# A change to a kernel

A Trainium2 kernel in raw Bass. Each change is traced through the code before it is run; then its result is given, and at the end why.

## The inputs

From the reference program:

~~~python
D_MODEL = 1024
BATCH = 1
SEQ = 1024
DEPTH = 1
HEAD_DIM = 64
SWA_Q_HEADS = 8
SWA_KV_HEADS = 2
SWA_GROUP = SWA_Q_HEADS // SWA_KV_HEADS
WINDOW = 128
SWA_BLOCK = 128
DIFF_HEADS = 4
DIFF_QBLOCK = 128
ROPE_THETA = 10000.0
N_EXPERTS = 32
TOP_K = 4
D_FF = D_MODEL
SWIGLU_LIMIT = 7.0
SWIGLU_ALPHA = 1.702
MOE_BLOCK = 128
RMS_EPS = 1e-5
SWA_Q_W = SWA_Q_HEADS * HEAD_DIM
SWA_KV_W = SWA_KV_HEADS * HEAD_DIM
DIFF_QK_W = DIFF_HEADS * 2 * HEAD_DIM
DIFF_V_W = DIFF_HEADS * 2 * HEAD_DIM
IN_SPLITS = (SWA_Q_W, SWA_KV_W, SWA_KV_W, DIFF_QK_W, DIFF_QK_W, DIFF_V_W, D_MODEL, D_MODEL)
IN_WIDTH = sum(IN_SPLITS)
kernel_name = "hybrid_swa_sink_diffattn_gated_moe"
_drawn_inputs = setup_inputs
def setup_inputs(seed: int = 0) -> dict:
    key = jax.random.key(seed)
    ks = jax.random.split(key, 22)
    n = lambda k, shape, s: jax.random.normal(k, shape, jnp.float32) * s
    L, D, E, F = DEPTH, D_MODEL, N_EXPERTS, D_FF
    return {
        "x": n(ks[0], (BATCH, SEQ, D), 1.0),
        "attn_norm_g": 1.0 + n(ks[1], (L, D), 0.01),
        "w_in": n(ks[2], (L, D, IN_WIDTH), D ** -0.5),
        "b_in": n(ks[3], (L, IN_WIDTH), 0.02),
        "swa_sinks": n(ks[4], (L, SWA_Q_HEADS), 0.5),
        "diff_lambda_q1": n(ks[5], (L, HEAD_DIM), 0.1),
        "diff_lambda_k1": n(ks[6], (L, HEAD_DIM), 0.1),
        "diff_lambda_q2": n(ks[7], (L, HEAD_DIM), 0.1),
        "diff_lambda_k2": n(ks[8], (L, HEAD_DIM), 0.1),
        "diff_subln_g": 1.0 + n(ks[9], (L, 2 * HEAD_DIM), 0.01),
        "w_swa_out": n(ks[10], (L, SWA_Q_W, D), SWA_Q_W ** -0.5),
        "w_diff_out": n(ks[11], (L, DIFF_V_W, D), DIFF_V_W ** -0.5),
        "w_o": n(ks[12], (L, D, D), D ** -0.5),
        "ffn_norm_g": 1.0 + n(ks[13], (L, D), 0.01),
        "router_w": n(ks[14], (L, D, E), D ** -0.5),
        "router_b": n(ks[15], (L, E), 0.01),
        "w1": n(ks[16], (L, E, D, 2 * F), D ** -0.5),
        "b1": n(ks[17], (L, E, 2 * F), 0.01),
        "w2": n(ks[18], (L, E, F, D), F ** -0.5),
        "b2": n(ks[19], (L, E, D), 0.01),
        "final_norm_g": 1.0 + n(ks[20], (D,), 0.01),
    }
def setup_inputs(seed=0):
    import zlib
    import numpy as np
    out = dict(_drawn_inputs(seed))
    spreads = {}
    factors = {'swa_sinks': 7.391,
     'diff_lambda_q1': 29.08,
     'diff_subln_g': 7.894,
     'b1': 8.0,
     'b2': 46.537,
     'final_norm_g': 200.0,
     'ffn_norm_g': 2.922,
     'router_b': 8.872}
    for name, (base, spread) in spreads.items():
        noise = np.random.default_rng([zlib.crc32(name.encode()), seed]).standard_normal(out[name].shape)
        drawn = base * np.exp(spread * noise) if base else spread * noise
        out[name] = __import__('jax').numpy.asarray(drawn.astype(out[name].dtype))
    for name, factor in factors.items():
        out[name] = (out[name] * factor).astype(out[name].dtype)
    return out
~~~

## The kernel

This version passes the check below. Parts that the changes do not touch are left out, as marked.

~~~python
import numpy as np
from contextlib import ExitStack
import concourse.bass as bass
from concourse import mybir
F32 = mybir.dt.float32
BF16 = mybir.dt.bfloat16
I32 = mybir.dt.int32
U32 = mybir.dt.uint32
ALU = mybir.AluOpType
ACT = mybir.ActivationFunctionType
AX = mybir.AxisListType
P = 128
D = 1024
S = 1024
NT = S // P
KD = D // P
HD = 64
SWA_HEADS, SWA_KV = 8, 2
DIFF_HEADS = 4
NEXP, TOPK = 32, 4
FF = 1024
EPS = 1e-5
ATT_SCALE = HD ** -0.5
LAM_INIT = 0.8 - 0.6
NEG = -1.0e30
C_QA, C_KA, C_VA, C_QB, C_KB, C_VB, C_GA, C_GB, C_END = 0, 512, 640, 768, 1280, 1792, 2304, 3328, 4352
NCAT = C_GA
CHUNKS = [(C_QA, 512), (C_KA, 256), (C_QB, 512), (C_KB, 512), (C_VB, 512)]
TURNED_CHUNKS = 4
# ... lines 30 to 36 stand in the diff
    causal = np.where(k <= q, 0.0, NEG).astype(np.float32)
    before = np.where(k > q, 0.0, NEG).astype(np.float32)
    pos = np.arange(S, dtype=np.float32)
    inv = np.float32(10000.0) ** (-np.arange(0, HD, 2, dtype=np.float32) / np.float32(HD))
    ang = (pos[:, None] * inv[None, :].astype(np.float32)).astype(np.float32)
    c, s = np.cos(ang).astype(np.float32), np.sin(ang).astype(np.float32)
    cos = np.concatenate([c, c], 1).reshape(NT, P, HD).transpose(1, 0, 2).reshape(P, NT * HD)
    sin = np.concatenate([-s, s], 1).reshape(NT, P, HD).transpose(1, 0, 2).reshape(P, NT * HD)
    return np.ascontiguousarray(np.concatenate([ident, before, causal], 1)), np.ascontiguousarray(np.concatenate([cos, sin], 1))
def units_before(kind, u):
    return sum(1 for x in UNITS[:u] if x[0] == kind)
def exps_before(u):
    return 2 * u + units_before("swa", u)
def low_turns(u):
    return u + units_before("swa", u)
def high_turns(u):
    return sum((2 if i else 0) if kind == "swa" else (1 if i > 3 else 0) for kind, i, _ in UNITS[:u])
SLABS = [(d, 0) for d in range(AHEAD)] + [(d, 1) for d in range(AHEAD)] + [(d, br) for d in range(AHEAD, KD) for br in range(2)]
SLOT_OF = [(n + 2, 1) if n < 2 else (n, 2) if n < 4 else (n % 4, n // 4 + 2 * (n % 4 // 2)) for n in range(len(SLABS))]
def gates_of(m):
    return [1] if m // 2 < AHEAD else [0, 1]
def gates_before(m, br):
    return sum(len(gates_of(x)) for x in range(m)) + gates_of(m).index(br)
def keys_of(unit):
    kind, i, _ = unit
    if kind == "diff":
        return list(range(i + 1))
    return [i - 1, i] if i else [0]
def program(nc, a):
    with ExitStack() as kept:
        tabs_s = kept.enter_context(nc.sbuf_tensor("tabs_s", [P, 3 * P], F32))
        reg_h = kept.enter_context(nc.sbuf_tensor("reg_h", [P, 8192], F32))
        reg_r = kept.enter_context(nc.sbuf_tensor("reg_r", [P, 3 * 8192], F32))
# ... lines 70 to 72 left out
def attention_half(nc, a, tabs_s, reg_h, reg_r, x_back):
# ... lines 74 to 77 left out
    with ctx:
        def sb(name, shape, dt=F32):
            return ctx.enter_context(nc.sbuf_tensor(name, shape, dt))
        def sem(name):
            return ctx.enter_context(nc.semaphore(name))
        pair = [ctx.enter_context(nc.psum_tensor(f"pair{i}", [P, 1024], F32)) for i in range(2)]
        bank = [pair[i // 2][:, 512 * (i % 2):512 * (i % 2 + 1)] for i in range(4)]
        bank += [ctx.enter_context(nc.psum_tensor(f"bank{i}", [P, 512], F32))[:, :] for i in range(4, 8)]
        ident, causal, band = tabs_s[:, 0:P], tabs_s[:, 2 * P:3 * P], tabs_s[:, P:3 * P]
# ... lines 87 to 98 left out
        lamv = sb("lamv", [P, 4 * HD])
        early = sb("early", [P, D + NCAT + 2 * NT * HD])
        g1_b = early[:, 0:D]
        bias_b = early[:, D:D + NCAT]
        cos_s = early[:, D + NCAT:D + NCAT + NT * HD].rearrange("p (t d) -> p t d", t=NT)
        sin_s = early[:, D + NCAT + NT * HD:].rearrange("p (t d) -> p t d", t=NT)
        reg_qa = sb("reg_qa", [P, 4096])
        reg_qb = sb("reg_qb", [P, 4096])
        reg_ka = sb("reg_ka", [P, 2048])
        reg_p = reg_r[:, 0:8192]
        reg_w = reg_r[:, 8192:16384]
        reg_kv = reg_r[:, 16384:]
        reg_g = sb("reg_g", [P, 2048])
        hT = reg_h[:, :].rearrange("p (k n) -> p k n", k=KD)
        x2 = reg_h[:, :].rearrange("p (t n) -> p t n", t=NT)
        qaT = reg_qa[:, :].rearrange("p (j n) -> p j n", j=4)
        qbT = reg_qb[:, :].rearrange("p (j n) -> p j n", j=4)
        kaT = reg_ka[:, 0:1024]
        va = reg_ka[:, 1024:2048].rearrange("p (t e) -> p t e", t=NT)
        kbT = reg_kv[:, 0:4096].rearrange("p (j n) -> p j n", j=4)
        vb = reg_kv[:, 4096:8192].rearrange("p (t e) -> p t e", t=NT)
        wo_s = reg_kv.rearrange("p (k n) -> p k n", k=KD)
        wch = [reg_w[:, i * 4096:(i + 1) * 4096] for i in range(2)]
        obn = reg_w[:, 4096:8192].rearrange("p (t j e) -> p t j e", t=NT, j=4)
        mixT = reg_w.rearrange("p (k n) -> p k n", k=KD)
        xin = [reg_p[:, i * 1024:(i + 1) * 1024] for i in range(2)]
        hn = [reg_p[:, 2048 + i * 1024:2048 + (i + 1) * 1024] for i in range(2)]
        junk = reg_p[:, 4096:5120]
        biased = [reg_p[:, 5120 + i * 512:5120 + (i + 1) * 512] for i in range(2)]
        roped = [reg_p[:, 6144 + i * 512:6144 + (i + 1) * 512] for i in range(2)]
        rot = [reg_p[:, 7168 + i * 512:7168 + (i + 1) * 512] for i in range(2)]
        probs = [[reg_p[:, (2 * b + c) * 1024:(2 * b + c + 1) * 1024] for c in range(2)] for b in range(2)]
        pT = [reg_p[:, 4096 + b * 1024:4096 + (b + 1) * 1024] for b in range(2)]
        junk_o = reg_p[:, 6144:6144 + P]
        w_sd = reg_p.rearrange("p (a j n) -> p a j n", a=2, j=4)
# ... lines 134 to 140 stand in the diff
        rms_ready = sem("rms_ready")
        h_ready = sem("h_ready")
        h_turned = sem("h_turned")
        hT_act, hT_dve = sem("hT_act"), sem("hT_dve")
        w_in_s = [sem("w_in0"), sem("w_in1")]
        proj_done, proj_taken = sem("proj_done"), sem("proj_taken")
# ... lines 147 to 152 stand in the diff
        pv_ready, o_taken = sem("pv_ready"), sem("o_taken")
        fill_done, fill_taken = sem("fill_done"), sem("fill_taken")
        subln_rms, scale_ready = sem("subln_rms"), sem("scale_ready")
        o_turned, obT_ready = sem("o_turned"), sem("obT_ready")
        wsd_in, wo_in = sem("wsd_in"), sem("wo_in")
        gw_in = [sem(f"gw_in{i}") for i in range(4)]
        gate_ready, gate_sig, y_ready, mix_done = sem("gate_ready"), sem("gate_sig"), sem("y_ready"), sem("mix_done")
        def gate_bank(m, br):
            return bank[br + 6 * (m % 2)]
        x_d = a["x"][0].rearrange("(t p) n -> t p n", p=P)
        w_in_d = a["w_in"][0].rearrange("(k p) n -> p k n", p=P)
        N_FIRST, N_ROPE, N_LATE = 2 * 16, 2 * 16, 10 * 16
        NPROJ = len(CHUNKS) * NT
        block = ctx.enter_context(nc.Block())
        @block.sync
        def _(sp):
            sp.dma_start(xin[0], x_d[0]).then_inc(x_in[0], 16)
            sp.dma_start(g1_b, a["attn_norm_g"][0].partition_broadcast(P)).then_inc(first_in, 16)
            sp.dma_start(tabs_s[:, :], tabs_d).then_inc(first_in, 16)
            sp.dma_start(xin[1], x_d[1]).then_inc(x_in[1], 16)
            def load_chunk(c):
                at, n = CHUNKS[c]
                if c >= 2:
                    sp.wait_ge(proj_done, NT * (c - 1))
                sp.dma_start(wch[c % 2][:, 0:8 * n].rearrange("p (k n) -> p k n", k=KD),
                             w_in_d[:, :, at:at + n]).then_inc(w_in_s[c % 2], 16)
            load_chunk(0)
            for t in range(2, NT):
                sp.wait_ge(h_ready, t - 1)
                sp.dma_start(xin[t % 2], x_d[t]).then_inc(x_in[t % 2], 16)
                if t == 3:
                    sp.dma_start(early[:, D + NCAT:], rope_d).then_inc(rope_in, 16)
                    sp.dma_start(bias_b, a["b_in"][0, 0:NCAT].partition_broadcast(P)).then_inc(rope_in, 16)
            load_chunk(1)
            for n, name in enumerate(("diff_lambda_q1", "diff_lambda_k1", "diff_lambda_q2", "diff_lambda_k2")):
                sp.dma_start(lamv[:, n * HD:(n + 1) * HD], a[name][0].partition_broadcast(P)).then_inc(late_in, 16)
# ... lines 189 to 194 left out
                                 a["b_in"][0, C_GA + 512 * n:C_GA + 512 * (n + 1)].rearrange("(k p) -> p k", p=P)).then_inc(late_in, 16)
            for c in range(2, len(CHUNKS)):
                load_chunk(c)
            w_ga_gb = [a["w_in"][0, :, at:at + D].rearrange("(k p) n -> p k n", p=P) for at in (C_GA, C_GB)]
            def load_gate(n):
                d, br = SLABS[n]
                slot, _ = SLOT_OF[n]
                sp.dma_start(ring[slot].rearrange("p (k n) -> p k n", k=KD),
                             w_ga_gb[br][:, :, d * P:(d + 1) * P]).then_inc(gw_in[slot], 16)
            load_gate(0)
            load_gate(1)
            for n in (2, 3):
                sp.wait_ge(fill_done, 2 * (n - 1))
                load_gate(n)
            sp.wait_ge(pv_ready, UNITS.index(("swa", NT - 1, 0)) + 1)
            load_gate(4)
            load_gate(5)
            for n in (6, 7):
                sp.wait_ge(fill_done, 2 * (n - 3))
                load_gate(n)
            w_swa = a["w_swa_out"][0].rearrange("(g j d) n -> g d j n", g=2, j=4)
            sp.wait_ge(pv_ready, NU)
            for g in range(2):
                sp.dma_start(w_sd[64 * g:64 * g + 64, 0, :, :], w_swa[g]).then_inc(wsd_in, 16)
            sp.dma_start(w_sd[:, 1, :, :], a["w_diff_out"][0].rearrange("(j p) n -> p j n", p=P)).then_inc(wsd_in, 16)
            sp.dma_start(wo_s, a["w_o"][0].rearrange("(k p) n -> p k n", p=P)).then_inc(wo_in, 16)
            for n in range(8, len(SLABS)):
                d, br = SLABS[n - 4]
                sp.wait_ge(gate_ready, gates_before(2 * d + 1, br) + 1)
                load_gate(n)
            sp.wait_ge(gate_ready, gates_before(2 * KD - 1, 1) + 1)
            for t in range(NT):
# ... lines 227 to 239 stand in the diff
        @block.scalar
        def _(act):
            def norm_rms(t):
                act.wait_ge(x_in[t % 2], 16 * (t // 2 + 1))
                act.activation(junk, xin[t % 2], ACT.Square, accum_out=ss1[:, t:t + 1])
                act.drain()
                act.activation(rms1[:, t:t + 1], ss1[:, t:t + 1], ACT.Sqrt, bias=eps_c, scale=1.0 / D).then_inc(rms_ready, 1)
            def store_h(t):
                act.wait_ge(h_turned, 2 * t + 1)
                act.activation(hT[:, 0:4, t * P:(t + 1) * P], bank[4 + 2 * (t % 2)][:, :].rearrange("p (k n) -> p k n", k=4),
                               ACT.Copy).then_inc(hT_act, 1)
            act.wait_ge(lam_dot, 1)
            def store_qk(n):
                c, t = divmod(n, NT)
                act.wait_ge(rope_turned, n + 1)
                b = bank[2 + n % 2]
                blk = slice(t * P, (t + 1) * P)
                if c == 1:
                    act.activation(kaT[:, blk], b[:, 0:P], ACT.Copy).then_inc(qk_stored, 1)
                else:
                    dst = {0: qaT, 2: qbT, 3: kbT}[c]
                    act.activation(dst[:, :, blk], b[:, :].rearrange("p (j n) -> p j n", j=4), ACT.Copy).then_inc(qk_stored, 1)
            for t in range(NT + 1):
                if t < NT:
                    norm_rms(t)
                if t >= 1:
                    store_h(t - 1)
                if t >= 3:
                    store_qk(t - 3)
            for n in range(NT - 2, TURNED_CHUNKS * NT):
                store_qk(n)
            act.wait_ge(lam_dot, 3)
            act.activation(lam_e, lam_s, ACT.Exp).then_inc(lam_exp, 1)
            def exps(u):
                kind, i, j = UNITS[u]
                n = len(keys_of(UNITS[u])) * P
                for c in range(2):
                    act.wait_ge(max_ready, 2 * u + c + 1)
                    if c == 0 and u >= 2:
                        act.wait_ge(low_turned, low_turns(u - 1))
                        act.wait_ge(high_turned, high_turns(u - 1))
                    if kind == "swa":
                        for h in range(4):
                            at = 4 * c + h
                            ins = act.activation(probs[u % 2][c][:, h * n:(h + 1) * n], pair[c][:, h * n:(h + 1) * n], ACT.Exp,
                                                 bias=nm8[:, at:at + 1], scale=ATT_SCALE, accum_out=ls8[:, at:at + 1])
                        ins.then_inc(exp_ready, 1)
                    else:
                        s = 2 * (u % 2) + c
                        act.activation(probs[u % 2][c][:, 0:n], pair[c][:, 0:n], ACT.Exp, bias=nm[:, s:s + 1],
                                       scale=ATT_SCALE, accum_out=lsum[:, s:s + 1]).then_inc(exp_ready, 1)
                if kind == "swa":
                    act.wait_ge(sinks_ready, i + 1)
                    act.activation(se8, sk8, ACT.Exp).then_inc(exp_ready, 1)
            def store_p(u):
                kind, i, j = UNITS[u]
                if kind == "swa":
                    for c in range(2):
                        act.wait_ge(low_turned, low_turns(u) + c + 1)
                        act.activation(pT_s[c][:, 0:512], bank[4][:, :], ACT.Copy).then_inc(pT_act, 1)
                    return
                w = min(len(keys_of(UNITS[u])) * P, 512)
                act.wait_ge(low_turned, low_turns(u) + 1)
                if u >= 2:
                    act.wait_ge(pv_ready, u - 1)
# ... lines 305 to 318 stand in the diff
                act.activation(mixT[:, d, half * 512:(half + 1) * 512], bank[7], ACT.Copy).then_inc(fill_taken, 1)
            act.wait_ge(late_in, N_LATE)
            filled = [sum(FILLS[:u]) // KD for u in range(NU + 1)]
            for u in range(NU + 2):
                if 1 <= u <= NU and filled[u] > filled[u - 1]:
# ... lines 324 to 329 stand in the diff
                    finish(u - 2)
            act.drain()
            act.activation(rmsb, ssb, ACT.Sqrt, bias=eps_c, scale=1.0 / (2 * HD)).then_inc(subln_rms, 1)
            for i in range(NT):
                act.wait_ge(o_turned, i + 1)
                act.activation(qbT[:, :, i * P:(i + 1) * P], bank[4 + i % 2].rearrange("p (j q) -> p j q", j=4),
                               ACT.Copy, scale=sub_c).then_inc(obT_ready, 1)
            for m in range(2 * KD):
                d, half = m // 2, m % 2
                for br in range(2):
                    if br in gates_of(m):
                        act.wait_ge(gate_ready, gates_before(m, br) + 1)
                        src = gate_bank(m, br)
                    else:
                        act.wait_ge(fill_taken, m + 1)
                        src = mixT[:, d, half * 512:(half + 1) * 512]
                    if m >= 2:
                        act.wait_ge(mix_done, m - 1)
                    act.activation(sg[m % 2][br], src, ACT.Sigmoid,
                                   bias=gate_bias[:, 8 * br + d:8 * br + d + 1]).then_inc(gate_sig, 1)
        @block.vector
        def _(dve):
            dve.memset(eps_c, EPS).then_inc(lam_dot, 1)
            def norm(t):
                dve.wait_ge(rms_ready, t + 1)
                dve.reciprocal(rstd1[:, t:t + 1], rms1[:, t:t + 1])
                dve.drain()
                if t >= 2:
                    dve.wait_ge(h_turned, 2 * (t - 1))
                dve.scalar_tensor_tensor(out=hn[t % 2], in0=xin[t % 2], scalar=rstd1[:, t:t + 1], in1=g1_b,
                                         op0=ALU.mult, op1=ALU.mult).then_inc(h_ready, 1)
            def store_h(t):
# ... lines 362 to 364 left out
            def bias_and_rope(n):
# ... lines 366 to 371 left out
                if c == 4:
                    dve.tensor_tensor(vb[:, t, :], b[:, :], bias_b[:, at:at + w], ALU.add).then_inc(proj_taken, 1)
# ... lines 374 to 378 left out
                dve.tensor_tensor(x[:, 0:w], b[:, 0:w], bias_b[:, at:at + w], ALU.add).then_inc(proj_taken, 1)
                dve.drain()
                heads = w // HD
# ... lines 382 to 385 left out
                for h in range(2):
                    dve.tensor_tensor(rv[:, :, h, :], xv[:, :, 1 - h, :],
                                      sv[:, h, :].unsqueeze(1).to_broadcast([P, heads, HD // 2]), ALU.mult)
                dve.drain()
                dve.tensor_tensor(x[:, 0:w].rearrange("p (h e) -> p h e", h=heads), x[:, 0:w].rearrange("p (h e) -> p h e", h=heads),
                                  cos_s[:, t, :].unsqueeze(1).to_broadcast([P, heads, HD]), ALU.mult)
# ... lines 392 to 408 left out
            for n in range(NT - 1, NPROJ):
                bias_and_rope(n)
            dve.wait_ge(late_in, N_LATE)
            for n in range(2):
                dve.tensor_tensor_reduce(junk_o[:, n * HD:(n + 1) * HD], lamv[:, 2 * n * HD:(2 * n + 1) * HD],
                                         lamv[:, (2 * n + 1) * HD:(2 * n + 2) * HD], 1.0, 0.0, ALU.mult, ALU.add,
                                         lam_s[:, n:n + 1]).then_inc(lam_dot, 1)
            dve.tensor_scalar(neg_sinks, sinks, -1.0, None, ALU.mult)
            dve.tensor_scalar(sub_c, sub_c, 1.0 - LAM_INIT, None, ALU.mult)
# ... lines 418 to 421 left out
            def maxima(u):
                kind, i, j = UNITS[u]
                n = len(keys_of(UNITS[u])) * P
                for c in range(2):
                    dve.wait_ge(score_ready, 2 * u + c + 1)
                    if kind == "swa":
# ... lines 428 to 432 left out
                        dve.scalar_tensor_tensor(out=nm8[:, 4 * c:4 * c + 4], in0=mx8[:, 4 * c:4 * c + 4], scalar=-ATT_SCALE,
                                                 in1=neg_sinks[:, 4 * c:4 * c + 4], op0=ALU.mult, op1=ALU.min).then_inc(max_ready, 1)
# ... lines 435 to 441 left out
                    if n > P:
                        dve.tensor_scalar(nm[:, s:s + 1], mx[:, s:s + 1], coef[:, c:c + 1], -ATT_SCALE, ALU.max, ALU.mult).then_inc(max_ready, 1)
                    else:
                        dve.tensor_scalar(nm[:, s:s + 1], mx[:, s:s + 1], -ATT_SCALE, None, ALU.mult).then_inc(max_ready, 1)
                if kind == "swa":
                    dve.drain()
                    dve.tensor_tensor(sk8, sinks, nm8, ALU.add).then_inc(sinks_ready, 1)
            def mix(u):
                kind, i, j = UNITS[u]
                n = len(keys_of(UNITS[u])) * P
                dve.wait_ge(exp_ready, exps_before(u + 1))
                if kind == "swa":
                    dve.tensor_tensor(ls8, ls8, se8, ALU.add)
                    dve.drain()
                    if i:
                        dve.wait_ge(diag_ready, 2 * i)
                    dve.reciprocal(r8, ls8).then_inc(r_ready, 1)
                    return
                s = 2 * (u % 2)
                r = rinv[:, 2 * (u % 4):2 * (u % 4) + 2]
                dve.reciprocal(r, lsum[:, s:s + 2])
                dve.drain()
                dve.scalar_tensor_tensor(out=mix_c[:, u % 2:u % 2 + 1], in0=lsum[:, s:s + 1], scalar=neg_lam, in1=r[:, 1:2],
                                         op0=ALU.mult, op1=ALU.mult)
                dve.drain()
                pr = probs[u % 2]
                dve.scalar_tensor_tensor(out=pr[0][:, 0:n], in0=pr[1][:, 0:n], scalar=mix_c[:, u % 2:u % 2 + 1], in1=pr[0][:, 0:n],
                                         op0=ALU.mult, op1=ALU.add).then_inc(mix_ready, 1)
            def store_p(u):
                kind, i, j = UNITS[u]
                n = len(keys_of(UNITS[u])) * P
                if kind == "swa" and i:
                    for c in range(2):
                        dve.wait_ge(high_turned, high_turns(u) + c + 1)
                        dve.tensor_copy(pT_s[c][:, 512:1024], bank[5][:, :]).then_inc(pT_dve, 1)
                elif kind == "diff" and n > 512:
                    dve.wait_ge(high_turned, high_turns(u) + 1)
# ... lines 479 to 489 stand in the diff
            dve.reciprocal(rstdb, rmsb)
            dve.drain()
            for i in range(NT):
                if i >= 2:
                    dve.wait_ge(o_turned, i - 1)
                dve.tensor_tensor(diag[i % 2], ident.unsqueeze(1).to_broadcast([P, 4, P]),
                                  rstdb[:, 4 * i:4 * i + 4].unsqueeze(2).to_broadcast([P, 4, P]), ALU.mult).then_inc(scale_ready, 1)
            for m in range(2 * KD):
                d, half = m // 2, m % 2
                for br in range(2):
                    dve.wait_ge(gate_sig, 2 * m + br + 1)
                    dve.wait_ge(y_ready, 2 * m + br + 1)
                    g = sg[m % 2][br]
                    ins = dve.tensor_tensor(g, g, bank[2 + br + 2 * (m % 2)], ALU.mult)
                dve.drain()
                dve.tensor_tensor(mixT[:, d, half * 512:(half + 1) * 512], sg[m % 2][0], sg[m % 2][1], ALU.add).then_inc(mix_done, 1)
        @block.tensor
        def _(pe):
            pe.wait_ge(first_in, N_FIRST)
            def turn_h(t):
                pe.wait_ge(h_ready, t + 1)
                for half in range(2):
                    if t >= 2:
                        pe.wait_ge(hT_act if half == 0 else hT_dve, t - 1)
                    for k in range(4):
                        ins = pe.transpose(bank[4 + 2 * (t % 2) + half][:, k * P:(k + 1) * P],
                                           hn[t % 2][:, (4 * half + k) * P:(4 * half + k + 1) * P], ident)
                    ins.then_inc(h_turned, 1)
            def project(n):
                c, t = divmod(n, NT)
                w = CHUNKS[c][1]
                if t == 0:
                    pe.wait_ge(w_in_s[c % 2], 16 * (c // 2 + 1))
                if n >= 2:
                    pe.wait_ge(proj_taken, n - 1)
# ... lines 525 to 531 left out
            def turn_rope(n):
                c, t = divmod(n, NT)
                if c >= TURNED_CHUNKS:
                    return
                pe.wait_ge(rope_ready, n + 1)
                if n >= 2:
                    pe.wait_ge(qk_stored, n - 1)
                for j in range(1 if c == 1 else 4):
                    ins = pe.transpose(bank[2 + n % 2][:, j * P:(j + 1) * P], roped[n % 2][:, j * P:(j + 1) * P], ident)
                ins.then_inc(rope_turned, 1)
            for t in range(NT):
                turn_h(t)
                if t >= 1:
                    project(t - 1)
                if t >= 2:
                    turn_rope(t - 2)
            for n in range(NT - 1, NPROJ):
                project(n)
                turn_rope(n - 1)
            turn_rope(NPROJ - 1)
            def scores(u):
                kind, i, j = UNITS[u]
                keys = keys_of(UNITS[u])
                k0, n = keys[0] * P, len(keys) * P
                if kind == "swa":
                    for c in range(2):
                        if u >= 1:
                            pe.wait_ge(exp_ready, exps_before(u - 1) + c + 1)
                    for h in range(4):
                        for c in range(2):
                            ins = pe.matmul(pair[c][:, h * n:(h + 1) * n], qaT[64 * c:64 * c + 64, h, i * P:(i + 1) * P],
                                            kaT[64 * c:64 * c + 64, k0:k0 + n], start=True, stop=True)
                            if h == 3:
                                ins.then_inc(score_ready, 1)
                    return
# ... lines 567 to 597 stand in the diff
                    ins = pe.transpose(bank[4 + m // 4][:, (m % 4) * P:(m % 4 + 1) * P],
                                       probs[u % 2][0][:, m * P:(m + 1) * P], ident)
                    if m == min(n, 4) - 1:
                        ins.then_inc(low_turned, 1)
                    elif m == n - 1:
                        ins.then_inc(high_turned, 1)
            def product(u):
                kind, i, j = UNITS[u]
                keys = keys_of(UNITS[u])
# ... lines 607 to 615 stand in the diff
                                            pT_s[c][:, m * 512:(m + 1) * 512], start=(m == 0), stop=(m == len(keys) - 1))
                else:
                    for m, kt in enumerate(keys):
                        ins = pe.matmul(bank[6][:, 0:P], pT[u % 2][:, m * P:(m + 1) * P], vb[:, kt, j * P:(j + 1) * P],
                                        start=(m == 0), stop=(m == len(keys) - 1))
                ins.then_inc(pv_ready, 1)
            def fill(at, n):
                for x in range(at, at + n):
                    g, k = divmod(x, KD)
                    d, half = divmod(g, 2)
                    slot, use = SLOT_OF[d]
                    if k == 0:
                        pe.wait_ge(gw_in[slot], 16 * use)
                        if g:
                            pe.wait_ge(fill_taken, g)
                    ins = pe.matmul(bank[7], ring[slot].rearrange("p (k n) -> p k n", k=KD)[:, k, :],
                                    hT[:, k, half * 512:(half + 1) * 512], start=(k == 0), stop=(k == KD - 1))
                    if k == KD - 1:
                        ins.then_inc(fill_done, 1)
            def gates(m):
                d, half = m // 2, m % 2
                for br in gates_of(m):
                    slot, use = SLOT_OF[SLABS.index((d, br))]
                    pe.wait_ge(gw_in[slot], 16 * use)
                    if m >= 2:
                        pe.wait_ge(gate_sig, 2 * (m - 2) + br + 1)
                    for k in range(KD):
                        ins = pe.matmul(gate_bank(m, br), ring[slot].rearrange("p (k n) -> p k n", k=KD)[:, k, :],
                                        hT[:, k, half * 512:(half + 1) * 512], start=(k == 0), stop=(k == KD - 1))
                    ins.then_inc(gate_ready, 1)
            def branches(m):
                d, half = m // 2, m % 2
                for br in range(2):
                    if m >= 2:
                        pe.wait_ge(mix_done, m - 1)
                    oT = (qaT, qbT)[br]
                    for j in range(4):
                        ins = pe.matmul(bank[2 + br + 2 * (m % 2)], w_sd[:, br, j, d * P:(d + 1) * P],
                                        oT[:, j, half * 512:(half + 1) * 512], start=(j == 0), stop=(j == 3))
                    ins.then_inc(y_ready, 1)
# ... lines 656 to 671 stand in the diff
                    pe.wait_ge(obT_ready, i - 1)
                for j in range(4):
                    ins = pe.matmul(bank[4 + i % 2][:, j * P:(j + 1) * P], obn[:, i, j, :], diag[i % 2][:, j, :], start=True, stop=True)
                ins.then_inc(o_turned, 1)
            pe.wait_ge(fill_taken, 2 * AHEAD)
            gates(1)
            pe.wait_ge(wsd_in, 48)
            pe.wait_ge(obT_ready, NT)
            for m in range(2 * KD):
                if m + 2 < 2 * KD:
                    gates(m + 2)
                branches(m)
            pe.wait_ge(wo_in, 16)
QB = 32
NG = P // QB
NPAD = 168
NBLOCKS = S * TOPK // QB + NEXP
PAIRS = NBLOCKS // 2
ROWS = S + QB
DG = D // NG
FG = FF // NG
TABROWS = NEXP * S + 6 * QB
W1P, W2P = 8, 4
SWIGLU_LIMIT, SWIGLU_ALPHA = 7.0, 1.702
def expert_constants():
    p = np.arange(P)
    f = np.zeros((P, 640), np.float32)
    f[:, 0:32] = np.arange(32)[None, :]
    f[:, 32:64] = 32 * np.arange(32)[None, :]
    f[:, 64:96] = S * np.arange(32)[None, :]
    f[:, 96:96 + NPAD] = np.arange(NPAD)[None, :]
    f[:, 264:264 + 32] = (p[:, None] <= np.arange(32)[None, :])
# ... lines 704 to 716 left out
def expert_half(nc, a, tabs_s, reg_h, reg_r, x_back):
# ... lines 718 to 722 left out
    ident = tabs_s[:, 0:P]
    xn_d = nc.dram_tensor("xn_rows", [ROWS, D], F32, kind="Internal").ap()
    acc_d = nc.dram_tensor("acc_rows", [ROWS, D], F32, kind="Internal").ap()
    tab_d = nc.dram_tensor("slot_rows", [TABROWS, 2], I32, kind="Internal").ap()
    xn_parts = xn_d.rearrange("r (j c) -> (r j) c", j=NG)
    acc_parts = acc_d.rearrange("r (j c) -> (r j) c", j=NG)
    with ExitStack() as ctx:
        def sb(name, shape, dt=F32):
            return ctx.enter_context(nc.sbuf_tensor(name, shape, dt))
        def sem(name):
            return ctx.enter_context(nc.semaphore(name))
        bank = [ctx.enter_context(nc.psum_tensor(f"xbank{i}", [P, 512], F32)) for i in range(8)]
# ... lines 735 to 949 left out
        def _(act):
# ... lines 951 to 958 left out
            def store_xn(t):
# ... lines 960 to 962 left out
                act.activation(xnT[t % 2][:, 0:4, :], bank[4 + 2 * (t % 2)][:, :].rearrange("p (k n) -> p k n", k=4), ACT.Copy).then_inc(xnT_act, 1)
# ... lines 964 to 982 left out
            def weigh_y(n, b):
                act.wait_ge(y_done, n + 1)
                act.wait_ge(rows_added, n * 16 + 16)
                act.activation(yrow[b], y_bank[b][:, 0:DG], ACT.Copy, scale=gate_a[:, bass.ds(n, 1), 1]).then_inc(y_taken, 1)
# ... lines 987 to 1011 left out
        def _(dve):
# ... lines 1013 to 1032 left out
            def norm(t):
# ... lines 1034 to 1042 left out
                for j in range(NG):
                    ins = dve.scalar_tensor_tensor(out=xn[t % 2][:, j * DG:(j + 1) * DG].rearrange("p (k q) -> p k q", q=QB),
                                                   in0=x2[:, t, :].rearrange("p (k j q) -> p j k q", j=NG, q=QB)[:, j],
                                                   scalar=rstd2[:, t:t + 1], in1=g2_b.rearrange("p (k j q) -> p j k q", j=NG, q=QB)[:, j],
                                                   op0=ALU.mult, op1=ALU.mult)
# ... lines 1048 to 1053 left out
            def best(t):
# ... lines 1055 to 1060 left out
                dve.tensor_scalar(ntop[:, t:t + 1], top[:, t, 0:1], -1.0, None, ALU.mult)
# ... lines 1062 to 1069 left out
            def place(t):
# ... lines 1071 to 1075 left out
                dve.tensor_tensor(placed[:, :, :], hot[t % 2][:, :, :], row_of[:, :].unsqueeze(1).to_broadcast([P, TOPK, NEXP]), ALU.mult)
                dve.tensor_scalar(pay_f[:, t, :, 1], ex[:, t, :], rexs[:, t:t + 1], None, ALU.mult)
# ... lines 1078 to 1112 left out
            dve.tensor_scalar(listf[0:1, 0, :], bank[2][0:1, 128:128 + NPAD], float(NEXP - 1), 16.0, ALU.min, ALU.mult)
            dve.drain()
            dve.scalar_tensor_tensor(out=listf[0:1, 1, :], in0=e_all[0:1, :], scalar=float(S), in1=iota_qn[0:1, :],
                                     op0=ALU.mult, op1=ALU.add)
# ... lines 1117 to 1119 left out
            dve.scalar_tensor_tensor(out=listi[0:1, 1, :], in0=bank[6][0:1, 0:NPAD], scalar=-float(QB), in1=listf[0:1, 1, :],
                                     op0=ALU.mult, op1=ALU.add)
# ... lines 1122 to 1124 left out
            dve.tensor_scalar(listi[0:1, 3, :], listf[0:1, 3, :], 2.0, None, ALU.mult)
# ... lines 1126 to 1131 left out
            def swiglu(n, b):
# ... lines 1133 to 1136 left out
                dve.scalar_tensor_tensor(out=ul, in0=ul, scalar=1.0, in1=gl, op0=ALU.add, op1=ALU.mult)
                dve.drain()
                dve.wait_ge(sig_ready, n + 1)
                dve.tensor_tensor(act_s, ul, sg, ALU.mult)
# ... lines 1141 to 1173 left out
            for t in range(NT):
# ... lines 1175 to 1177 left out
                dve.scalar_tensor_tensor(out=fin[t], in0=fin[t], scalar=rstd3[:, t:t + 1], in1=fin_g,
                                         op0=ALU.mult, op1=ALU.mult).then_inc(f_ready, 1)
        @block.tensor
        def _(pe):
            def turn_xn(t):
                pe.wait_ge(xn_ready, t + 1)
                for half in range(2):
                    if t >= 2:
                        pe.wait_ge(xnT_act if half == 0 else xnT_dve, t - 1)
                    for k in range(4):
                        ins = pe.transpose(bank[4 + 2 * (t % 2) + half][:, k * P:(k + 1) * P],
                                           xn[t % 2][:, (4 * half + k) * P:(4 * half + k + 1) * P], ident)
# ... lines 1190 to 1286 left out
def kernel(**inputs):
# ... lines 1288 to 1291 left out
    for name in _INS:
        v = np.ascontiguousarray(inputs[name])
        arrays[f"in_{name}"] = v
        args[name] = nc.dram_tensor(f"in_{name}", v.shape, mybir.dt.from_np(v.dtype), kind="ExternalInput").ap()
    args["out"] = nc.dram_tensor("out_rows", (1, S, D), F32, kind="ExternalOutput").ap()
# ... lines 1297 to 1299 left out
~~~

## The check

Each version is built for the chip and then run in the instruction-level simulator with its race detector on. The run must end, and the outputs must be finite and agree with the reference within bounds. A version can fail by a data race, a semaphore race, a deadlock, NaN or inf, wrong values, a read of memory that it has not written, or a refusal by the build. The simulator fills memory that was never written with NaN and refuses most reads of bytes that still belong to an earlier tile. The race detector takes semaphore waits and drains, with what follows from them, as order. Queue order serves between TensorE's matmuls and transposes, except in the row-tile case below; on another engine it does not order a compute instruction's write after an earlier compute instruction's read, whatever the distance. It also counts as data races, when nothing orders them, two engines on one PSUM bank and 32-partition quadrant, reads included; two matmuls from different row tiles of one tiling mode into one bank and quadrant; and two Pool instructions in which different Q7 cores both read or both write the same 16 partitions, the cores being counted from each operand's start partition. A wait on an engine's compute instruction covers its earlier compute instructions. Most reads of SBUF or PSUM bytes last written under another tensor's name are refused, padding included.

## Change 1, to the kernel above

~~~diff
--- before.py
+++ after.py
@@ -30,7 +30,7 @@
 UNITS = [(kind, i, j) for i in range(NT) for kind, j in [("swa", 0)] + [("diff", j) for j in range(4)]]
 NU = len(UNITS)
 AHEAD = 4
-FILLS = [2] * 15 + [2, 2, 2, 1, 1] * 2 + [2, 2, 1, 1, 1] + [2, 1, 1, 1, 1] + [1, 1, 1, 1, 1]
+FILLS = [4, 4, 3, 3, 2] + [3, 3, 2, 2, 2] + [2] * 5 + [2, 2, 2, 1, 1] + [1, 1, 2, 1, 1] + [1] * 5 + [1, 1, 1, 1, 0] + [1, 1, 1, 0, 0]
 def shape_constants():
     q, k = np.arange(P)[:, None], np.arange(P)[None, :]
     ident = np.eye(P, dtype=np.float32)
@@ -134,7 +134,8 @@
         ring = [reg_ka[:, 0:1024], reg_ka[:, 1024:2048], reg_g[:, 0:1024], reg_g[:, 1024:2048]]
         pT_s = [early[:, c * 1024:(c + 1) * 1024] for c in range(2)]
         diag = [early[:, 2048 + c * 512:2048 + (c + 1) * 512].rearrange("p (j q) -> p j q", j=4) for c in range(2)]
-        junk_q = early[:, 3072:3072 + P]
+        junk_q, ones = early[:, 3072:3072 + P], early[:, 3200:3200 + HD]
+        rows = early[:, 3328:3840]
         sg = [[early[:, (2 * b + c) * 512:(2 * b + c + 1) * 512] for c in range(2)] for b in range(2)]
         first_in, rope_in, late_in = sem("first_in"), sem("rope_in"), sem("late_in")
         x_in = [sem("x_in0"), sem("x_in1")]
@@ -147,6 +148,7 @@
         rope_ready, rope_turned, qk_stored = sem("rope_ready"), sem("rope_turned"), sem("qk_stored")
         lam_dot, lam_exp = sem("lam_dot"), sem("lam_exp")
         score_ready, max_ready, exp_ready = sem("score_ready"), sem("max_ready"), sem("exp_ready")
+        ones_ready, rows_done, rows_taken, swa_taken = sem("ones_ready"), sem("rows_done"), sem("rows_taken"), sem("swa_taken")
         sinks_ready, r_ready, diag_ready = sem("sinks_ready"), sem("r_ready"), sem("diag_ready")
         mix_ready, low_turned, high_turned = sem("mix_ready"), sem("low_turned"), sem("high_turned")
         pT_act, pT_dve = sem("pT_act"), sem("pT_dve")
@@ -227,13 +229,14 @@
                 sp.dma_start(x2[:, t, :], x_d[t]).then_inc(x_back[t], 16)
         @block.gpsimd
         def _(pool):
+            pool.wait_ge(proj_taken, NPROJ)
+            pool.memset(ones, 1.0).then_inc(ones_ready, 1)
             for u in range(NU):
                 kind, i, j = UNITS[u]
                 if kind == "swa":
                     pool.wait_ge(r_ready, i + 1)
                     if i:
-                        pool.wait_ge(low_turned, low_turns(u))
-                        pool.wait_ge(high_turned, high_turns(u))
+                        pool.wait_ge(pv_ready, UNITS.index(("swa", i - 1, 0)) + 1)
                     for c in range(2):
                         pool.tensor_tensor(diag[c], ident.unsqueeze(1).to_broadcast([P, 4, P]),
                                            r8[:, 4 * c:4 * c + 4].unsqueeze(2).to_broadcast([P, 4, P]), ALU.mult).then_inc(diag_ready, 1)
@@ -305,14 +308,17 @@
                 act.activation(pT[u % 2][:, 0:w], bank[4][:, 0:w], ACT.Copy).then_inc(pT_act, 1)
             def finish(u):
                 kind, i, j = UNITS[u]
+                if kind == "swa":
+                    return
                 act.wait_ge(pv_ready, u + 1)
-                if kind == "swa":
-                    act.activation(qaT[:, :, i * P:(i + 1) * P], bank[6][:, :].rearrange("p (j q) -> p j q", j=4),
-                                   ACT.Copy).then_inc(o_taken, 1)
-                    return
                 r = rinv[:, 2 * (u % 4):2 * (u % 4) + 1]
                 act.activation(junk_q, bank[6][:, 0:P], ACT.Square, scale=r, accum_out=ssb[:, 4 * i + j:4 * i + j + 1])
                 act.activation(obn[:, i, j, :], bank[6][:, 0:P], ACT.Copy, scale=r).then_inc(o_taken, 1)
+            def take_rows(i):
+                act.wait_ge(rows_done, i + 1)
+                if i:
+                    act.wait_ge(swa_taken, i)
+                act.activation(rows, bank[4], ACT.Copy).then_inc(rows_taken, 1)
             def take_fill(g):
                 d, half = divmod(g, 2)
                 act.wait_ge(fill_done, g + 1)
@@ -324,6 +330,8 @@
                     take_fill(filled[u - 1])
                 if u < NU:
                     exps(u)
+                if u >= 2 and UNITS[u - 2][0] == "swa":
+                    take_rows(UNITS[u - 2][1])
                 if 1 <= u <= NU:
                     store_p(u - 1)
                 if u >= 2:
@@ -479,11 +487,19 @@
                     if u >= 2:
                         dve.wait_ge(pv_ready, u - 1)
                     dve.tensor_copy(pT[u % 2][:, 512:n], bank[5][:, 0:n - 512]).then_inc(pT_dve, 1)
+            def divide(u):
+                kind, i, j = UNITS[u]
+                dve.wait_ge(pv_ready, u + 1)
+                dve.wait_ge(rows_taken, i + 1)
+                dve.tensor_tensor(qaT[:, :, i * P:(i + 1) * P], bank[6][:, :].rearrange("p (j q) -> p j q", j=4),
+                                  rows.rearrange("p (j q) -> p j q", j=4), ALU.mult).then_inc(swa_taken, 1)
             for u in range(NU + 1):
                 if 1 <= u <= NU:
                     mix(u - 1)
                 if u < NU:
                     maxima(u)
+                if u >= 2 and UNITS[u - 2][0] == "swa":
+                    divide(u - 2)
                 if 1 <= u <= NU:
                     store_p(u - 1)
             dve.wait_ge(subln_rms, 1)
@@ -567,31 +583,29 @@
                 for c in range(2):
                     if u >= 1:
                         pe.wait_ge(exp_ready, exps_before(u - 1) + c + 1)
-                    for h in range(0, n, 512):
-                        w = min(512, n - h)
+                for h in range(0, n, 512):
+                    w = min(512, n - h)
+                    for c in range(2):
                         ins = pe.matmul(pair[c][:, h:h + w], qbT[64 * c:64 * c + 64, j, i * P:(i + 1) * P],
                                         kbT[64 * c:64 * c + 64, j, k0 + h:k0 + h + w], start=True, stop=True)
-                    ins.then_inc(score_ready, 1)
-            def turn_p(u):
+                        if h + w == n:
+                            ins.then_inc(score_ready, 1)
+            def turn_p(u, c=0):
                 kind, i, j = UNITS[u]
                 n = len(keys_of(UNITS[u]))
-                if u >= 1:
-                    pe.wait_ge(pT_act, low_turns(u))
-                    if high_turns(u):
-                        pe.wait_ge(pT_dve, high_turns(u))
+                if u + c:
+                    pe.wait_ge(pT_act, low_turns(u) + c)
+                    if high_turns(u) + (c if i else 0):
+                        pe.wait_ge(pT_dve, high_turns(u) + (c if i else 0))
+                if u and UNITS[u - 1][0] == "swa":
+                    pe.wait_ge(rows_taken, units_before("swa", u))
                 if kind == "swa":
-                    for c in range(2):
-                        pe.wait_ge(diag_ready, 2 * i + c + 1)
-                        if c:
-                            pe.wait_ge(pT_act, low_turns(u) + 1)
-                            if i:
-                                pe.wait_ge(pT_dve, high_turns(u) + 1)
-                        for m in range(n):
-                            for h in range(4):
-                                ins = pe.matmul(bank[4 + m][:, h * P:(h + 1) * P],
-                                                probs[u % 2][c][:, (h * n + m) * P:(h * n + m + 1) * P], diag[c][:, h, :],
-                                                start=True, stop=True)
-                            ins.then_inc(low_turned if m == 0 else high_turned, 1)
+                    pe.wait_ge(exp_ready, exps_before(u) + c + 1)
+                    for m in range(n):
+                        for h in range(4):
+                            ins = pe.transpose(bank[4 + m][:, h * P:(h + 1) * P],
+                                               probs[u % 2][c][:, (h * n + m) * P:(h * n + m + 1) * P], ident)
+                        ins.then_inc(low_turned if m == 0 else high_turned, 1)
                     return
                 pe.wait_ge(mix_ready, u + 1 - units_before("swa", u + 1))
                 for m in range(n):
@@ -607,9 +621,17 @@
                 pe.wait_ge(pT_act, low_turns(u + 1))
                 if high_turns(u + 1):
                     pe.wait_ge(pT_dve, high_turns(u + 1))
+                if u >= 2:
+                    pe.wait_ge(o_taken, u - units_before("swa", u))
                 if u >= 1:
-                    pe.wait_ge(o_taken, u)
+                    pe.wait_ge(swa_taken, units_before("swa", u))
                 if kind == "swa":
+                    if i == 0:
+                        pe.wait_ge(ones_ready, 1)
+                    pe.wait_ge(diag_ready, 2 * i + 2)
+                    for c in range(2):
+                        ins = pe.matmul(bank[4][64 * c:64 * c + 64, :], ones, diag[c].rearrange("p j q -> p (j q)"), start=True, stop=True)
+                    ins.then_inc(rows_done, 1)
                     for m, kt in enumerate(keys):
                         for c in range(2):
                             ins = pe.matmul(bank[6][64 * c:64 * c + 64, :], va[:, kt, c * HD:(c + 1) * HD],
@@ -656,16 +678,22 @@
             pe.wait_ge(qk_stored, TURNED_CHUNKS * NT)
             pe.wait_ge(proj_taken, NPROJ)
             for u in range(NU + 2):
+                kinds = [UNITS[u - back][0] if 0 <= u - back < NU else None for back in range(3)]
                 if u < NU:
                     scores(u)
                 if u >= 2:
                     product(u - 2)
+                if kinds[2] == "swa":
+                    fill(sum(FILLS[:u]), FILLS[u])
                 if 1 <= u <= NU:
                     turn_p(u - 1)
-                if u < NU:
+                if kinds[0] and kinds[2] != "swa":
                     fill(sum(FILLS[:u]), FILLS[u])
+                if kinds[1] == "swa":
+                    turn_p(u - 1, 1)
             gates(0)
-            pe.wait_ge(o_taken, NU)
+            pe.wait_ge(o_taken, 4 * NT)
+            pe.wait_ge(swa_taken, NT)
             for i in range(NT):
                 pe.wait_ge(scale_ready, i + 1)
                 if i >= 2:
~~~

### Trace

1. The hunks in order.
   - FILLS is redistributed over the 40 units.
   - `ones` = early[3200:3264] and `rows` = early[3328:3840] are new views.
   - Semaphores ones_ready, rows_done, rows_taken and swa_taken are new.
   - Pool gains a memset, and its diag wait moves from low/high_turned to pv_ready.
   - ACT: `finish` skips swa; `take_rows` copies bank 4 to rows.
   - The ACT loop calls take_rows between exps and store_p.
   - DVE: `divide` multiplies bank 6 by rows into qaT.
   - PE scores: the diff loops swap to h outer, c inner.
   - PE turn_p: swa becomes plain transposes, one call per c.
   - PE product: new o_taken/swa_taken waits, plus a ones matmul into bank 4.
   - PE loop: fill moves, a second turn_p call is added, and the final waits change.

2. FILLS sum: 16+12+10+8+6+5+4+3 = 64 = 4 slabs × 2 halves × 8, with 40 entries. `fill` waits `fill_taken, g` at k == 0, and ACT runs take_fill(g-1) only at the head of the iteration after the group ends. Does any trip cross a multiple of 8 inside itself, stalling PE before a turn_p that ACT needs? Cumulative ends: 4, 8, 11, 14, 16, 19, 22, 24, 26, 28, 30, 32, 34, 36, 38, 40, 42, 44, 45, 46, 47, 48, 50, 51, 52, 53, 54, 55, 56, 57, 58, 59, 60, 61, 61, 62, 63, 64, 64, 64. Multiples of 8 fall only at trip ends (u=1, 4, 7, 11, 15, 21, 28, 37). Each new group therefore opens at a later trip.

3. The delicate openings are u=2, 12, 22 (fill ahead of turn_p) and 16 (fill ahead of the second turn). At u=2, fill_taken 1 comes from the head of ACT trip 2. That needs ACT trip 1: exps(1) and store_p(0), hence both turns of unit 0, which PE issued in trip 1. At u=16, take_fill(4) needs ACT trip 15 with store_p(14), turned in PE trip 15. At u=22, group 5 ended in trip 21, where turn_p(20,1) also ran. No cycle. The fill condition fires once per u<40: the early branch at u=5i+2 (2..37), the late one otherwise. Slot reloads wait on fill_done 2, 4, 6, 8, and `load_gate(4)` on pv_ready 36, so ring contents stay in step.

4. New bytes. D+NCAT = 3328, so ones lies in the tail of bias_b and rows exactly covers cos (512 wide). Could DVE still read them? `pool.wait_ge(proj_taken, NPROJ)` waits for the fortieth bias add, the last bias_b read, and cos uses in chunks 0–3 precede it on DVE. ACT's first rows write follows rows_done 1, behind ones_ready, behind that wait. junk_q ends at 3200 and diag at 3072; no overlap. All of it is one tensor, `early`, and ones is set before PE reads it.

5. swa order for u=5i, in PE trip u+1: turn_p(u,0) waits exp_ready exps_before(u)+1; turn_p(u,1) waits +2 and pT_act low_turns(u)+1. For u=0 those are 1, then 2 and pT_act 1; high_turns(0)+0 = 0 skips pT_dve. For u=5: exps_before = 11, so 12 and 13; low_turns(5) = 6, so pT_act 6 then 7; pT_dve 0 skipped, then 1. ACT store_p(5) waits low_turned 7 then 8, each raised by one turn. ACT and DVE reads of banks 4 and 5 therefore end before each rewrite.

6. PE trip u+2: product(u) waits pT_act low_turns(u+1), both copies out of bank 4, then writes the ones product there. Does turn_p(u+1), later in that trip, overwrite it? `if u and UNITS[u - 1][0] == "swa": pe.wait_ge(rows_taken, units_before("swa", u))` holds it: 1 for u+1=1, 8 for u+1=36. ACT trip u+2 does exps(u+2), take_rows, then store_p(u+1), so rows_taken precedes the copy that needs the turn. exps(u+2) needs scores(u+2), which heads PE's trip, and maxima(u+2), which precedes divide on DVE. No cycle.

7. Bank 6: product(1) waits swa_taken 1; product(2) o_taken 2−1 = 1 and swa_taken 1; product(5) o_taken 4; product(35) o_taken 28, swa_taken 7. Only diffs now raise o_taken, four per i, so 32 at the end equals 4*NT. divide waits pv_ready u+1 and rows_taken i+1, and DVE runs it in trip u+2, before PE trip u+3 needs it. DVE's last divide is at trip 37 of 41. ACT's next rows write waits swa_taken i, closing the write-after-read.

8. Values. ones^T · diag[c] gives r8[q, 4c+h] at column h*128+q on partitions 64c..64c+63. Bank 6 carries head h, query q there, dims of group c. The unnormalised probs times 1/l equals the old result. divide has one PSUM input, which the Trainium skill (PSUM page) allows, and its output is SBUF. The two c matmuls start groups in separate quadrants, so one start does not clear the other's bits.

9. diag reuse: Pool for i waits pv_ready of swa i−1 (u=5 waits 1), raised after the ones matmuls that read diag. r8 is rewritten only after diag_ready 2i. PE's product waits diag_ready 2i+2. DVE's later writes to diag after the loop follow divide(35)'s pv_ready 36, hence those reads and Pool's last write. Did anything lean on the removed diag_ready in turn_p? Probs of swa units are read by PE alone, and exps(u+2) waits low_turns(u+1) and high_turns(u+1), which count both turns. ls8 and se8 rewrites five units later sit behind max_ready and sinks_ready.

10. Diff scores: c=0 and c=1 are different row tiles, and the Trainium skill (PSUM page) makes two row tiles in one bank a collision. c=0 writes only pair[0] and c=1 only pair[1], so the interleave shares no bank. Both exp_ready waits precede the first matmul. For n=1024 the increments fall at h=512, c=0 then c=1, matching DVE's 2u+c+1; for n≤512 they fall at h=0.

11. qaT: divide writes block i after pv_ready u+1, hence after scores(u) read it; `branches` reads follow swa_taken 8. Bank 4 at the o_turned stage follows product(39)'s pT_act wait. First-use banks 4 and 6 were read by store_h; exp_ready and proj_taken 40 already order those reads.

12. Four more semaphores and a same-size `early` add no space. Forecast: the riskiest access is the ones product in bank 4 between two transposes. It is closed by `pT_act` before it and `rows_taken` after it, and no printed line leaves a gap, so a pass is expected.

Verdict before the run: it passes the check (chance of passing: 90 in 100).

### Result

The version passed the check. It also gave the right result on a Trainium2 chip.

## Why change 1 passed

A near version deadlocked:

~~~text
DeadlockException: Deadlock detected!
simulate(): machine quiescent with 17 timeline(s) still parked — deadlock:
  Core 0: PE waits for ACT, ACT waits for PE.
  The program has branches, so an instruction said to be still to come may never run.
  Core 0: PE is stuck at I-2961 (Matmult, kernel.py:653): fill_taken (Sem145) is 0 and must be >= 1. ACT I-315 (Activation, kernel.py:325) would add 1, but comes 1 instruction after I-313, where ACT is stuck; 7 more instructions would add to it.
[cut]
~~~

From that version to this one:

~~~diff
--- before.py
+++ after.py
@@ -31,5 +31,5 @@
 NU = len(UNITS)
 AHEAD = 4
-FILLS = [4, 3, 3, 2, 2] + [3, 3, 2, 2, 2] + [2] * 5 + [2, 2, 2, 1, 1] + [2, 2, 1, 1, 1] + [1] * 5 + [1, 1, 1, 1, 0] * 2
+FILLS = [4, 4, 3, 3, 2] + [3, 3, 2, 2, 2] + [2] * 5 + [2, 2, 2, 1, 1] + [1, 1, 2, 1, 1] + [1] * 5 + [1, 1, 1, 1, 0] + [1, 1, 1, 0, 0]
 def shape_constants():
     q, k = np.arange(P)[:, None], np.arange(P)[None, :]
~~~

The easiest place to break was the moved fill. In PE trips where `kinds[2] == "swa"`, `fill` now runs ahead of `turn_p(u - 1)`. `fill` starts group g with `pe.wait_ge(fill_taken, g)`. ACT raises that in `take_fill`, at the head of the trip after the group's end, behind the previous trip's `store_p`. A group boundary inside such a fill is therefore a cycle.

The near version's FILLS opens 4, 3, 3, with running sums 4, 7, 10. At u=2 it issues items 7, 8 and 9. Item 7 ends group 0 and item 8 waits for `fill_taken` 1 before `turn_p(1)` is issued. ACT trip 2 reaches `store_p(1)`, which needs `low_turned` 3 from that turn. `take_fill(0)` stands at the head of ACT trip 3. The message gives PE waiting for `fill_taken` at 0 against 1, with ACT stuck shortly before the instruction that would add it. That ACT's I-313 is the copy in `store_p(1)` is likely; the message does not name it.

The passing list opens 4, 4, 3. Group 0 ends in trip 1, so `take_fill(0)` heads ACT trip 2, needing only trip 1's turns. All eight groups end at trip ends. The rule comes from the code's waits and in-order queues; the message confirms the cycle.

The trace in hindsight. Steps 2 and 3 decided it. They asked whether a multiple of 8 falls inside a trip "before a turn_p that ACT needs", which is the near version's failure. The recount agrees: running sums reach 8, 16, 24, 32, 40, 48, 56 and 64 at u=1, 4, 7, 11, 15, 21, 28 and 37, and the openings ahead of a turn are u=2, 12, 16 and 22. The pass settles, for the simulator, the doubts on the ones product in bank 4, the reuse of `early`, and the shared `swa_taken` and `o_taken` counts. The correct chip output is a separate result.

To carry over. When a fill that waits on another engine is moved ahead of the work that engine needs first, take running sums of its schedule and check that no group boundary falls inside one of the moved trips.
